# A change to a kernel

A Trainium2 kernel in Tile. Each change is traced through the code before it is run; then its result is given, and at the end why.

## The inputs

From the reference program:

~~~python
D_MODEL = 2048
BATCH = 1
SEQ = 256
DEPTH = 1
LRU_WIDTH = D_MODEL
LRU_BLOCKS = 16
LRU_BLOCK_DIM = LRU_WIDTH // LRU_BLOCKS
LRU_C = 8.0
CONV_WIDTH = 4
CONV_LEFT = 2
N_HEADS = 16
N_KV_HEADS = 4
HEAD_DIM = 128
GROUP = N_HEADS // N_KV_HEADS
ATTN_WIDTH = N_HEADS * HEAD_DIM
KV_WIDTH = N_KV_HEADS * HEAD_DIM
WINDOW = 128
BLOCK = 128
ROPE_THETA = 500000.0
ROT_DIM = HEAD_DIM // 4
NORM_EPS = 1e-6
IN_SPLITS = (LRU_WIDTH, LRU_WIDTH, ATTN_WIDTH, KV_WIDTH, KV_WIDTH, ATTN_WIDTH, D_MODEL, D_MODEL)
IN_WIDTH = sum(IN_SPLITS)
kernel_name = 'hybrid_rglru_swa_gqa_encoder_block'
_drawn_inputs = setup_inputs
def setup_inputs(seed: int = 0) -> dict:
    key = jax.random.key(seed)
    ks = jax.random.split(key, 16)
    def nrm(k, shape, fan_in):
        return jax.random.normal(k, shape, jnp.float32) * (fan_in ** -0.5)
    L = DEPTH
    x = jax.random.normal(ks[0], (BATCH, SEQ, D_MODEL), jnp.float32)
    norm_pre_w = 1.0 + 0.02 * jax.random.normal(ks[1], (L, D_MODEL), jnp.float32)
    w_in = nrm(ks[2], (L, D_MODEL, IN_WIDTH), D_MODEL)
    conv_w = nrm(ks[3], (L, CONV_WIDTH, LRU_WIDTH), CONV_WIDTH)
    conv_b = 0.01 * jax.random.normal(ks[4], (L, LRU_WIDTH), jnp.float32)
    lru_w_r = nrm(ks[5], (L, 2, LRU_BLOCKS, LRU_BLOCK_DIM, LRU_BLOCK_DIM), LRU_BLOCK_DIM)
    lru_b_r = 0.01 * jax.random.normal(ks[6], (L, 2, LRU_WIDTH), jnp.float32)
    lru_w_i = nrm(ks[7], (L, 2, LRU_BLOCKS, LRU_BLOCK_DIM, LRU_BLOCK_DIM), LRU_BLOCK_DIM)
    lru_b_i = 0.01 * jax.random.normal(ks[8], (L, 2, LRU_WIDTH), jnp.float32)
    a_c = jax.random.uniform(ks[9], (L, 2, LRU_WIDTH), jnp.float32, minval=0.9, maxval=0.999)
    sig = a_c ** (1.0 / LRU_C)
    lru_lambda = jnp.log(sig) - jnp.log1p(-sig)
    attn_sink = jax.random.normal(ks[10], (L, N_HEADS), jnp.float32)
    w_proj_a = nrm(ks[11], (L, LRU_WIDTH, D_MODEL), LRU_WIDTH)
    w_proj_b = nrm(ks[12], (L, ATTN_WIDTH, D_MODEL), ATTN_WIDTH)
    w_out = nrm(ks[13], (L, D_MODEL, D_MODEL), D_MODEL)
    norm_post_w = 1.0 + 0.02 * jax.random.normal(ks[14], (L, D_MODEL), jnp.float32)
    return {'x': x, 'norm_pre_w': norm_pre_w, 'w_in': w_in, 'conv_w': conv_w, 'conv_b': conv_b,
            'lru_w_r': lru_w_r, 'lru_b_r': lru_b_r, 'lru_w_i': lru_w_i, 'lru_b_i': lru_b_i,
            'lru_lambda': lru_lambda, 'attn_sink': attn_sink, 'w_proj_a': w_proj_a,
            'w_proj_b': w_proj_b, 'w_out': w_out, 'norm_post_w': norm_post_w}
def setup_inputs(seed=0):
    import zlib
    import numpy as np
    out = dict(_drawn_inputs(seed))
    spreads = {}
    factors = {'lru_b_r': 27.411, 'lru_b_i': 8.0, 'attn_sink': 8.0, 'norm_post_w': 11.267}
    for name, (base, spread) in spreads.items():
        noise = np.random.default_rng([zlib.crc32(name.encode()), seed]).standard_normal(out[name].shape)
        drawn = base * np.exp(spread * noise) if base else spread * noise
        out[name] = __import__('jax').numpy.asarray(drawn.astype(out[name].dtype))
    for name, factor in factors.items():
        out[name] = (out[name] * factor).astype(out[name].dtype)
    return out
~~~

## The kernel

This version passes the check below. Parts that the changes do not touch are left out, as marked.

~~~python
import numpy as np
from contextlib import ExitStack
import concourse.bass as bass
import concourse.tile as tile
from concourse import mybir
F32 = mybir.dt.float32
F32R = mybir.dt.float32r
AF = mybir.ActivationFunctionType
ALU = mybir.AluOpType
PSUM = bass.MemoryType.PSUM
P = 128
D = 2048
S = 256
KT = D // P
HEADS = 16
KV = 4
ROT = 32
EPS = 1e-6
UNITS = 29
CHAIN = 2
AWAY = 8
DECAY = 10
SPIN = 10
G = 1
LRU0 = 14
LRU_PACE = 24
XE = (41, 47, 52, 66)
XN = 16
HEAD0 = 5
HEADS_PACE = 3
X_SPREAD = (12, 0.88)
K_LATER = 14
YE = (8, 12, 18, 26)
TM1 = 12
FIRST = 8
ROWS = 10
U0, GL0, Q0, K0, V0, GA0, ML0, MA0 = 0, 2048, 4096, 6144, 6656, 7168, 9216, 11264
PV_NORM = 0
PV_CW = 16
PV_CB = PV_CW + 64
PV_BR = PV_CB + 16
PV_BI = PV_BR + 32
PV_LAM = PV_BI + 32
PV_SINK = PV_LAM + 32
PV_N = PV_SINK + 16
def wall_rows():
    quads = lambda m, *cs: [("quad", m, c, i) for c in cs for i in range(4)]
    blocks = lambda c, a: [("blk", "w_in", c + n * P, 0) for n in range(a, 16)]
    four = lambda c: [c + n * 512 for n in range(4)]
    keys = quads("w_in", U0, *four(ML0), *four(MA0), *four(Q0), K0, V0)
    keys += blocks(GL0, 0) + blocks(GA0, 0) + blocks(U0, 4)
    for m in ("w_proj_a", "w_proj_b", "w_out"):
        keys += quads(m, *four(0))
    return {k: n for n, k in enumerate(keys)}
SEVEN = {
    "p1": (0, 0, "r"), "p2": (0, 1, None), "q5": (1, 0, "r"), "n3": (1, 1, "q"),
    "n7": (1, 0, "q"), "n6": (0, 0, "q"), "q4": (0, 1, "q"),
}
LATE = {
    "p1": (0, 0, "r"), "n7": (1, 0, "n", (1, 1)), "p2": (0, 1, None), "q5": (1, 0, "r"),
    "n6": (1, 1, "r"), "n3": (1, 1, None), "q4": (0, 1, "r"),
}
GROUP = {"p1": "p", "p2": "p", "q5": "q", "n3": "q", "n7": "n", "n6": "n", "q4": "q4"}
BASE_AHEAD = 7
OE3 = -22
def body(ctx, tc, x, xT, wall, wlru, pvec, npost, ident_d, mask_d, rope_d, out):
    nc = tc.nc
    const = ctx.enter_context(tc.tile_pool(name="const", bufs=1))
    units = ctx.enter_context(tc.tile_pool(name="units", bufs=UNITS))
    chain = ctx.enter_context(tc.tile_pool(name="chain", bufs=CHAIN))
    ring = ctx.enter_context(tc.tile_pool(name="ring", bufs=3))
    small = ctx.enter_context(tc.tile_pool(name="small", bufs=2))
    away = ctx.enter_context(tc.tile_pool(name="away", bufs=1, space=bass.MemoryType.DRAM))
    psum = ctx.enter_context(tc.tile_pool(name="psum", bufs=4, space=PSUM))
    ctx.enter_context(tc.manual_schedule())
    def unit(name, dt=F32, shape=(P, 4, S)):
        return units.tile(list(shape), dt, tag="u", name=name)
    def bank(name, shape=(P, 2, S)):
        return psum.tile(list(shape), F32, tag="bg", name=name, bufs=4)
    def banks(name, shape=(P, 2, 2, S)):
        return psum.tile(list(shape), F32, tag="mm", name=name, bufs=2)
    def half_unit(name, tag, dt=F32, bufs=2):
        return small.tile([P, 2, S], dt, tag=tag, name=name, bufs=bufs)
    def pair_unit(name):
        return unit(name, F32R, (P, 2, 2, S))
    def tiny(name, n=2):
        return small.tile([P, n], F32, tag="tiny", name=name, bufs=24)
    def parts_of(h, l, src, cast=nc.scalar.copy):
        cast(h, src)
        nc.vector.tensor_tensor(l, src, h.bitcast(F32), ALU.subtract)
    def lag_parts(h, l, src):
        nc.scalar.copy(h, src)
        soon(lambda: nc.vector.tensor_tensor(l, src, h.bitcast(F32), ALU.subtract))
    def put_away(name, t):
        d = away.tile(list(t.shape), F32, tag=name, name=f"{name}_away")
        nc.sync.dma_start(d, t.bitcast(F32))
        return d
    def take_back(name, d, dt=F32, shape=(P, 4, S)):
        t = unit(name, dt, shape)
        nc.sync.dma_start(t.bitcast(F32), d)
        return t
    rows_of = wall_rows()
    steps, due = [], {}
    now = [0]
    def at(hs, fn):
        assert hs >= now[0], (hs, now[0])
        due.setdefault(hs, []).append(fn)
    first = {}
    def early(hs, fn):
        first[hs] = fn
    def soon(fn, d=1):
        at(now[0] + d, fn)
    raws, highs, lows = {}, {}, {}
    grow, grown, base, bases = {}, set(), {}, {}
    def raw_tile(i):
        return ring.tile([P, 2048], F32, tag="raw", name=f"raw{i}", bufs=3)
    def parts_tiles(i):
        highs[i], lows[i] = (ring.tile([P, 2048], F32R, tag=f"w{s}", name=f"w{s}{i}", bufs=3) for s in "hl")
    def fetch(i):
        if i >= len(steps) or i in raws or i in grown:
            return
        key = wall[rows_of[steps[i][0]]]
        if i in base:
            raws[i] = [unit(f"pair{i}_{h}", F32, (P, 1024)) for h in range(2)]
            for h, t in enumerate(raws[i]):
                sl = slice(h * 1024, (h + 1) * 1024)
# ... lines 127 to 129 left out
        if steps[i][2]:
            raws[i] = chain.tile([P, 2048], F32, tag="c", name=f"chain{i}")
        else:
            raws[i] = raw_tile(i)
        nc.sync.dma_start(raws[i], key)
    def pieces(i):
        if isinstance(raws[i], list):
            return [(slice(h * 1024, (h + 1) * 1024), t) for h, t in enumerate(raws[i])]
        return [(slice(0, 2048), raws[i])]
    def split(q, c=0, w=1024, cast=nc.scalar.copy):
        i, c = q // 2, q % 2 * 1024 + c
        if c == 0:
            parts_tiles(i)
        parts_of(highs[i][:, c:c + w], lows[i][:, c:c + w], raws[i][:, c:c + w], cast)
    def mm3(ps, wh, wl, xh, xl, start, stop):
        nc.tensor.matmul(ps, wh, xh, start=start, stop=False)
        nc.tensor.matmul(ps, wh, xl, start=False, stop=False)
        nc.tensor.matmul(ps, wl, xh, start=False, stop=stop)
    def add_pair(name, m, c, n, act, done):
        got = {}
        def half(j, h, wh, wl):
            if j == 0 and h == 0:
                got["ps"] = banks(name)
            ps = got["ps"][:, j]
            def row(wide, ks):
                for k in ks:
                    sl = slice(k * P, (k + 1) * P)
                    a = act[k // 2][:, k % 2]
                    if wide:
                        nc.tensor.matmul(ps, wh[:, sl], a, start=k == 0, stop=k == KT - 1)
                    else:
                        nc.tensor.matmul(ps[:, 1], wl[:, sl], a[:, 0], start=False, stop=False)
            if h == 0:
                row(True, range(12))
            else:
                row(True, range(12, KT - 1))
                row(False, range(KT))
                row(True, range(KT - 1, KT))
            if j == 1 and h == 1:
                soon(lambda: done(got["ps"]))
        return [(("blk", m, c + (n + j) * P, 0), lambda h, wh, wl, j=j: half(j, h, wh, wl), None) for j in range(2)]
    def total(dst, ps):
        t = half_unit("total", "lo", F32, 1)
        nc.scalar.copy(t, ps[:, :, 1])
        soon(lambda: nc.vector.tensor_tensor(dst, ps[:, :, 0], t, ALU.add))
    def add_rows(name, m, c, act, done, spare=False, last=False):
        got, held = [], []
        def products(t, g, low, js, w):
            ts = slice(t * P, (t + 1) * P)
            for j in js:
                k = 4 * g + j
                a = act[k // 2][:, k % 2, :, ts]
                for m in range(1 if low else 2):
                    nc.tensor.matmul(got[t], a[:, m], w[:, j * 512:(j + 1) * 512], start=k == 0 and m == 0 and not low, stop=low and k == KT - 1)
        def half(g, h, wh, wl):
            if g == 0 and h == 0:
                if spare:
                    got.extend(bank(f"{name}{t}", (P, 512)) for t in range(2))
                else:
                    ps = banks(name, (P, 2, 512))
                    got.extend(ps[:, t] for t in range(2))
            apart = last and g >= 2
            for t in range(1 if apart else 2):
                products(t, g, False, range(3) if h == 0 else range(3, 4), wh)
            if h == 1:
                for t in range(1 if apart else 2):
                    products(t, g, True, range(4), wl)
                if apart:
                    held.extend([(1, g, False, range(4), wh), (1, g, True, range(4), wl)])
            if g == 3 and h == 1:
                if last:
                    done(0, got[0])
                    for a in held:
                        products(*a)
                    done(1, got[1])
                else:
                    soon(lambda: [done(t, got[t]) for t in range(2)])
        return [(("quad", m, c, g), lambda h, wh, wl, g=g: half(g, h, wh, wl), None) for g in range(4)]
    warm = const.tile([P, 1], F32, name="warm")
    eps = const.tile([P, 1], F32, name="eps")
    ones = const.tile([P, P], F32, name="ones")
# ... lines 211 to 215 left out
    for _ in range(SPIN):
        nc.tensor.matmul(spin[:, 0:P], ones, ones, start=True, stop=True)
    pv = const.tile([P, PV_N], F32, name="pv")
    nc.scalar.dma_start(pv, pvec)
    norm = lambda k: pv[:, PV_NORM + k:PV_NORM + k + 1]
    ident = const.tile([P, P], F32, name="ident")
    mask = const.tile([P, 2, S], F32, name="mask")
    rope = const.tile([P, 2, 2, ROT], F32, name="rope")
    rbc = const.tile([P, S], F32, name="rbc")
    xt = [unit(f"xT{i}") for i in range(4)]
    xs = []
# ... lines 227 to 237 left out
    def scale_x(i, j):
        if j % 2 == 0:
            xs.append(pair_unit(f"xs{2 * i + j // 2}"))
        h, l = xs[-1][:, j % 2, 0], xs[-1][:, j % 2, 1]
        nc.scalar.activation(h, xt[i][:, j], AF.Copy, scale=norm(4 * i + j))
        nc.vector.scalar_tensor_tensor(l, xt[i][:, j], norm(4 * i + j), h.bitcast(F32), ALU.mult, ALU.subtract)
# ... lines 244 to 251 left out
    def square(i):
        sq[i] = unit(f"sq{i}")
        nc.scalar.activation(sq[i], xt[i], AF.Square)
    def sq_add(i):
        nc.vector.tensor_tensor(sq[0], sq[0], sq.pop(i), ALU.add)
    def row_sum():
        a = sq[0]
        nc.vector.tensor_tensor(a[:, 0:2], a[:, 0:2], a[:, 2:4], ALU.add)
        nc.vector.tensor_tensor(a[:, 0], a[:, 0], a[:, 1], ALU.add)
    def row_scale():
        rps = bank("rps")
        nc.tensor.matmul(rps[:, 0], ones, sq.pop(0)[:, 0], start=True, stop=True)
        nc.scalar.activation(rbc, rps[:, 0], AF.Sqrt, scale=1.0 / D, bias=eps)
        nc.vector.reciprocal(rbc, rbc)
    xn = []
    def weigh(i):
        for j in range(4):
            nc.scalar.activation(xt[i][:, j], xt[i][:, j], AF.Copy, scale=norm(4 * i + j))
    def normal(i):
        t = xt[i]
        nc.vector.tensor_tensor(t, t, rbc.unsqueeze(1).to_broadcast([P, 4, S]), ALU.mult)
    def xn_parts(i):
        for j in range(2):
            a = pair_unit(f"xn{2 * i + j}")
            xn.append(a)
            parts_of(a[:, :, 0], a[:, :, 1], xt[i][:, 2 * j:2 * j + 2])
# ... lines 278 to 285 left out
        at(i, lambda i=i: square(i))
# ... lines 287 to 290 left out
    rtok = const.tile([P, 2], F32, name="rtok")
    def token_scale():
        for t in range(2):
            dg = small.tile([P, P], F32, tag="diag", name=f"diag{t}", bufs=1)
            nc.vector.tensor_tensor(dg, rbc[:, t * P:(t + 1) * P], ident, ALU.mult)
            nc.scalar.activation(dg, dg, AF.Copy, accum_out=rtok[:, t:t + 1])
    at(ROWS + 3, token_scale)
    at(6, lambda: nc.sync.dma_start(ident, ident_d))
    def load_tables():
        nc.sync.dma_start(mask, mask_d)
        nc.sync.dma_start(rope, rope_d)
    at(20, load_tables)
    ups = []
    def u_quad(g, h, wh, wl):
        if g == 0 and h == 0:
            ups.extend(banks(f"u_ps{b}") for b in range(2))
        for j in (2 * h, 2 * h + 1):
            k = 4 * g + j
            a = xs[k // 2][:, k % 2]
            for n, (w, m) in enumerate(((wh, 0), (wh, 1), (wl, 0))):
                for b in range(4):
                    sl = slice(j * 512 + b * P, j * 512 + (b + 1) * P)
                    nc.tensor.matmul(ups[b // 2][:, b % 2, 0], w[:, sl], a[:, m], start=k == 0 and n == 0, stop=k == KT - 1 and n == 2)
    steps += [(("quad", "w_in", U0, g), lambda h, wh, wl, g=g: u_quad(g, h, wh, wl), None) for g in range(4)]
    upads = {}
    def upad_tile(n):
        upads[n] = unit(f"up{n}")
        return upads[n][:, 0:2]
    def scaled(dst, ps):
        nc.vector.tensor_tensor(dst, ps, rbc.unsqueeze(1).to_broadcast([P, 2, S]), ALU.mult)
    def evac_quad(n):
        scaled(upad_tile(n), ups[n // 2][:, :, 0])
    at(ROWS + 1, lambda: evac_quad(0))
    at(ROWS + 1, lambda: evac_quad(2))
    cpos = const.tile([P, 32], F32, name="cpos")
    cneg = const.tile([P, 32], F32, name="cneg")
    lam = pv[:, PV_LAM:PV_LAM + 32]
    ab, e, den, s2, pl, rl = (const.tile([P, 32], F32, name=f"sp_{n}") for n in ("ab", "e", "den", "s2", "pl", "rl"))
    horner = lambda n: lambda: nc.vector.scalar_tensor_tensor(pl, pl, 1.0 / n, s2, ALU.add, ALU.mult)
    for i, fn in enumerate([
        lambda: nc.vector.scalar_tensor_tensor(ab, lam, -1.0, lam, ALU.mult, ALU.max),
        lambda: nc.scalar.activation(e, ab, AF.Exp, scale=-1.0),
        lambda: nc.vector.tensor_scalar(den, e, 2.0, None, ALU.add),
        lambda: nc.vector.reciprocal(den, den),
        lambda: nc.vector.tensor_tensor(e, e, den, ALU.mult),
        lambda: nc.vector.tensor_tensor(s2, e, e, ALU.mult),
        lambda: nc.vector.tensor_scalar(pl, s2, 1.0 / 19, None, ALU.mult),
        *(horner(n) for n in (17, 15, 13, 11, 9, 7, 5, 3)),
        lambda: nc.vector.scalar_tensor_tensor(pl, pl, 1.0, e, ALU.add, ALU.mult),
        lambda: nc.vector.tensor_scalar(rl, lam, -8.0, 0.0, ALU.mult, ALU.max),
        lambda: nc.vector.scalar_tensor_tensor(cpos, pl, 16.0, rl, ALU.mult, ALU.add),
        lambda: nc.vector.tensor_scalar(cneg, cpos, -1.0, None, ALU.mult),
    ]):
        at(DECAY + i // 2, fn)
    sgl, sga = [], []
    ya, yb = [None] * 8, [None] * 8
    def lru_pair(n, b):
        v = {}
        def load():
            v["raw"] = unit(f"lraw{n}", F32, (P, 1024))
            nc.sync.dma_start(v["raw"], wlru[n // 2])
        def weights():
            v["wh"] = unit(f"lwh{n}", F32R, (P, 1024))
            v["wl"] = unit(f"lwl{n}", F32R, (P, 1024))
            lag_parts(v["wh"], v["wl"], v.pop("raw"))
        taps = lambda j: pv[:, PV_CW + (n + j) * 4:PV_CW + (n + j) * 4 + 4]
        def centre(j):
            if j == 0:
                v["u"] = upads[n][:, 2:4]
            cb = pv[:, PV_CB + n + j:PV_CB + n + j + 1]
            nc.scalar.activation(v["u"][:, j], upads[n][:, j], AF.Identity, scale=taps(j)[:, 2:3], bias=cb)
        def conv(j):
            up, u, cw = upads[n][:, j], v["u"][:, j], taps(j)
            for tap in (0, 1, 3):
                a, b = max(0, 2 - tap), min(S, S + 2 - tap)
                nc.vector.scalar_tensor_tensor(u[:, a:b], up[:, a + tap - 2:b + tap - 2], cw[:, tap:tap + 1], u[:, a:b], ALU.mult, ALU.add)
            if j == 1:
                upads.pop(n)
        def u_parts():
            v["uh"] = half_unit(f"uh{n}", "ph", F32R, 1)
            v["ul"] = half_unit(f"ul{n}", "pl", F32R, 1)
            lag_parts(v["uh"], v["ul"], v["u"])
        def gates(j):
            for d in range(2):
                ps = v["g", j, d] = bank(f"gate{n}_{j}{d}")
                for g in range(2):
                    c = j * 512 + (2 * g + d) * P
                    mm3(ps[:, g], v["wh"][:, c:c + P], v["wl"][:, c:c + P], v["uh"][:, j], v["ul"][:, j], True, True)
        def sigmoids(j):
            if j == 0:
                v["gr"] = unit(f"gr{n}")
                v["gi"] = unit(f"gi{n}")
            for d in range(2):
                ps = v.pop(("g", j, d))
                b = d * 16 + n + j
                nc.scalar.activation(v["gr"][:, 2 * d + j], ps[:, 0], AF.Sigmoid, bias=pv[:, PV_BR + b:PV_BR + b + 1])
                nc.scalar.activation(v["gi"][:, 2 * d + j], ps[:, 1], AF.Sigmoid, bias=pv[:, PV_BI + b:PV_BI + b + 1])
        def gated():
            for d in range(2):
                nc.vector.tensor_tensor(v["gi"][:, 2 * d:2 * d + 2], v["gi"][:, 2 * d:2 * d + 2], v["u"], ALU.mult)
        def decays(key, f, c, d):
            if d == 0:
                v[key] = unit(f"{key}{n}")
            for j in range(2):
                b = d * 16 + n + j
                nc.scalar.activation(v[key][:, 2 * d + j], v["gr"][:, 2 * d + j], f, scale=c[:, b:b + 1])
        def scale1():
            nc.vector.scalar_tensor_tensor(v["th"], v["gr"], 1.0, v["th"], ALU.add, ALU.mult)
        def scans():
            a, h, b = v["a"], v["gr"], v["gi"]
            for j in range(2):
                nc.vector.tensor_tensor_scan(h[:, j], a[:, j], b[:, j], 0.0, ALU.mult, ALU.add)
                nc.vector.tensor_tensor_scan(h[:, 2 + j, ::-1], a[:, 2 + j, ::-1], b[:, 2 + j, ::-1], 0.0, ALU.mult, ALU.add)
        def gate_out():
            h = v["gr"]
            y = sgl[n // 4][:, n % 4:n % 4 + 2]
            nc.vector.tensor_tensor(h[:, 0:2], h[:, 0:2], h[:, 2:4], ALU.add)
            nc.vector.tensor_tensor(y, h[:, 0:2], y, ALU.mult)
            v.clear()
        at(max(b - 4, 7), load)
        for d, fn in (
            (-1, lambda: [centre(j) for j in range(2)]), (0, lambda: conv(0)), (1, lambda: conv(1)), (2, weights), (3, u_parts),
            (6, lambda: gates(0)), (7, lambda: gates(1)), (7, lambda: sigmoids(0)), (8, lambda: sigmoids(1)),
            (9, lambda: decays("th", AF.Tanh, cpos, 0)), (9, lambda: decays("th", AF.Tanh, cpos, 1)), (9, gated),
            (10, lambda: decays("a", AF.Exp, cneg, 0)), (11, lambda: decays("a", AF.Exp, cneg, 1)),
            (11, lambda: nc.scalar.activation(v["gr"], v["a"], AF.Square)), (12, scale1),
            (13, lambda: nc.scalar.activation(v["th"], v["th"], AF.Sqrt)),
            (16, lambda: nc.vector.tensor_tensor(v["gi"], v["gi"], v["th"], ALU.mult)),
            (17, scans), (19, gate_out),
        ):
            at(b + d + (G if d > 5 else 0), fn)
    def silu_evac(units_list, n):
        def done(ps):
            if n % 4 == 0:
                units_list.append(unit(f"sg{n}"))
            dst = units_list[n // 4][:, n % 4:n % 4 + 2]
            sg = half_unit(f"sig{n}", "p")
            total(dst, ps)
            soon(lambda: nc.scalar.activation(sg, dst, AF.Sigmoid), 2)
            soon(lambda: nc.vector.tensor_tensor(dst, dst, sg, ALU.mult), 3)
        return done
    def u_evac(n):
        return lambda ps: total(upad_tile(n), ps)
    tm, sm, ms, whole = {}, {}, {}, {}
    def gate_take(units_of, c, t, ps, scale=1.0):
        if c not in units_of:
            units_of[c] = unit(f"mg{c}", F32, (P, 2, 512))
        nc.scalar.activation(units_of[c][:, t], ps, AF.Sigmoid, scale=scale)
        if units_of is tm and c in (0, 3):
            return
        name = "sm" if units_of is sm else "tm"
        written[name, c] = written.get((name, c), 0) + 1
        if written[name, c] == 2:
            soon(lambda: gone.update({(name, c): put_away(f"{name}{c}", units_of.pop(c))}), AWAY)
    gone, written = {}, {}
    def gate_evac(units_of, c, scaled=False):
        return lambda t, ps: gate_take(units_of, c, t, ps, rtok[:, t:t + 1] if scaled else 1.0)
    kv = {}
    def add_heads(name, col, then, act=None, later=0):
        v = {}
        def evac(t, ps):
            if t == 0:
                v["t"] = unit(f"{name}t", F32, (P, 2, 512))
            nc.scalar.activation(v["t"][:, t], ps, AF.Copy, scale=1.0 if act is None else rtok[:, t:t + 1])
            if t == 1:
                soon(rotate, 1 + later)
                soon(flip, 3 + later)
                for q in range(2):
                    soon(lambda q=q: part(q), 4 + q + later)
        def rotate():
            r = v["t"].rearrange("p t (h d) -> p t h d", h=4)
            both = small.tile([P, 2, 2, 4, ROT], F32, tag="lo", name=f"{name}r", bufs=1)
            c, m = both[:, 0], both[:, 1]
            table = lambda i, a, b: rope[:, :, i, a:b].unsqueeze(2).to_broadcast([P, 2, 4, b - a])
            half = ROT // 2
            nc.vector.tensor_tensor(m[:, :, :, 0:half], r[:, :, :, half:ROT], table(1, 0, half), ALU.mult)
            nc.vector.tensor_tensor(m[:, :, :, half:ROT], r[:, :, :, 0:half], table(1, half, ROT), ALU.mult)
            nc.vector.tensor_tensor(c, r[:, :, :, 0:ROT], table(0, 0, ROT), ALU.mult)
            nc.vector.tensor_tensor(r[:, :, :, 0:ROT], c, m, ALU.add)
        def flip():
            turned = banks(f"{name}p")
            for q in range(2):
                v[q] = turned[:, q]
                for j in range(2):
                    n = 2 * q + j
                    for t in range(2):
                        nc.tensor.transpose(v[q][:, j, t * P:(t + 1) * P], v["t"][:, t, n * P:(n + 1) * P], ident)
        def part(q):
            if q == 0:
                v["h"], v["l"] = unit(f"{name}h", F32R), unit(f"{name}l", F32R)
            lag_parts(v["h"][:, 2 * q:2 * q + 2], v["l"][:, 2 * q:2 * q + 2], v[q])
            if q == 1:
                then(v["h"], v["l"])
                v.clear()
        return add_rows(f"{name}_", "w_in", col, act or xn, evac, act is not None)
    steps += add_heads("k", K0, lambda h, l: kv.update(kh=h, kl=l), xs, K_LATER)
    def v_evac(t, ps):
        if t == 0:
            kv["vh"], kv["vl"] = (unit(f"v{s}", F32R, (P, 2, 512)) for s in "hl")
        vh, vl = kv["vh"][:, t], kv["vl"][:, t]
        nc.scalar.activation(vh, ps, AF.Copy, scale=rtok[:, t:t + 1])
        nc.vector.scalar_tensor_tensor(vl, ps, rtok[:, t:t + 1], vh.bitcast(F32), ALU.mult, ALU.subtract)
    steps += add_rows("v_", "w_in", V0, xs, v_evac)
    def spread(plain, woven, start, every):
        plain, at_ = list(plain), [start + int(n // 2 * 2 * every) for n in range(len(woven))]
        for n, i in reversed(list(enumerate(at_))):
            plain.insert(i, woven[n])
        assert at_[-1] <= len(plain) - len(woven), (at_, len(plain))
        return plain
    def add_seven(name, m, cols, left, take, seven=SEVEN):
        ps, t = {}, {}
        order = list(seven)
        late = order.index("n7") < order.index("n3")
        def half(op, s, h, wh, wl):
            fresh = op in ("p1", "q5", "n7", "q4")
            if fresh and s == 0 and h == 0:
                ps[GROUP[op]] = bank(f"{name}{op}", (P, 512))
            d = ps[GROUP[op]]
            for low, js in ((False, range(3)),) if h == 0 else ((False, range(3, 4)), (True, range(4))):
                for j in js:
                    k = 4 * s + j
                    for n, x in enumerate(left(op, k)[:1 if low else 2]):
                        nc.tensor.matmul(d, x, (wl if low else wh)[:, j * 512:(j + 1) * 512], start=fresh and k == 0 and n == 0 and not low, stop=low and k == 7, skip_group_check=not fresh)
            if s == 1 and h == 1:
                soon(lambda: after(op, d))
        def scrap(n):
            if n // 2 not in t:
                t[n // 2] = unit(f"{name}t{n}", F32, (P, 2, 512))
            return t[n // 2][:, n % 2]
        def after(op, d):
            tt = nc.vector.tensor_tensor
            if op == "p1":
                t["p1"] = scrap(0)
                nc.scalar.copy(t["p1"], d)
            elif op == "p2":
                take(0, 0, d)
            elif op == "q5":
                t["q5"] = scrap(1)
                nc.scalar.copy(t["q5"], d)
            elif op == ("n7" if late else "n3"):
                t["x"] = scrap(2)
                nc.scalar.copy(t["x"], d)
            elif op == "n3":
                tt(t["x"], d, t["x"], ALU.add)
                soon(lambda x=t["x"]: take(0, 1, x))
            elif op == "n7":
                tt(t["x"], t["x"], d, ALU.subtract)
            elif op == "n6":
                w = t["w"] = scrap(3)
                tt(w, d, t["p1"], ALU.subtract)
                if late:
                    tt(t["x"], w, t["x"], ALU.subtract)
                else:
                    tt(t["x"], t["x"], w, ALU.add)
                tt(t["q5"], t["q5"], w, ALU.add)
                soon(lambda x=t["x"], y=t["q5"]: [take(0, 1, x) if not late else None, take(1, 1, y)])
            else:
                tt(t["w"], d, t["w"], ALU.subtract)
                soon(lambda w=t["w"]: take(1, 0, w))
                t.clear()
        out = []
        for op, (c, r, key, *first_load) in seven.items():
            for i in range(2):
                for c0, r0 in first_load:
                    bases[("quad", m, cols[c], 2 * r + i), (name, key, i)] = ("quad", m, cols[c0], 2 * r0 + i)
                out.append((("quad", m, cols[c], 2 * r + i), lambda h, wh, wl, op=op, i=i: half(op, i, h, wh, wl), key and (name, key, i)))
        return out
    def sums(name, y, keep=None):
        fm = lambda r, c, n: y[2 * c + n][:, :, r * P:(r + 1) * P]
        eight = lambda u: u.rearrange("p a (b c) -> p (a b) c", c=P)
        e, out = {}, {}
        def less(d, a, b):
            e[d] = e[b] if isinstance(b, str) else eight(unit(f"{name}{d}"))
            for n in range(2):
                f = [e[o][:, 4 * n:4 * n + 4] if isinstance(o, str) else fm(*o, n) for o in (a, b)]
                nc.vector.tensor_tensor(e[d][:, 4 * n:4 * n + 4], *f, ALU.subtract)
        def split_of(d):
            h, l = (unit(f"{name}{d}{s}", F32R, (P, 8, P)) for s in "hl")
            lag_parts(h, l, e[d])
            out[d] = (h, l)
        def when(hs, gap=2):
            for (d, a, b), n in zip((("e1", (1, 0), (1, 1)), ("e2", (0, 0), "e1"), ("e4", (0, 1), "e2"), ("e3", (1, 0), (0, 0))), hs):
                at(n, lambda d=d, a=a, b=b: less(d, a, b))
                if keep is not None:
                    at(n + 3, lambda d=d: keep.update({d: put_away(f"{name}{d}", e[d])}))
                at(n + gap, lambda d=d: split_of(d))
            at(hs[2] + 4, lambda: [e.pop(d) for d in ("e1", "e2", "e4")])
            at(hs[3] + 4, lambda: e.pop("e3"))
        return out, when
    def lefts(pairs, e):
        of = {"p1": (0, 0), "p2": (0, 1), "q4": (1, 1), "q5": "e1", "n3": "e4", "n7": "e3", "n6": "e2"}
        def left(op, k):
            o = of[op]
            if isinstance(o, str):
                return [a[:, k] for a in e[o]]
            k += 8 * o[1]
            return [pairs[k // 2][:, k % 2, m, o[0] * P:(o[0] + 1) * P] for m in range(2)]
        return left
    kept = {}
    xe, xe_when = sums("xe", xt, kept)
    xe_when(XE)
    plain = []
    gl_pair = lambda c: add_pair(f"gl{2 * c}", "w_in", GL0, 2 * c, xn, silu_evac(sgl, 2 * c))
    ga_pair = lambda c: add_pair(f"ga{2 * c}", "w_in", GA0, 2 * c, xn, silu_evac(sga, 2 * c))
    u_pair = lambda c: add_pair(f"u{2 * c}", "w_in", U0, 2 * c, xn, u_evac(2 * c))
    for c in range(8):
        plain += gl_pair(c) + ga_pair(c) + (u_pair(c + 2) if c < 6 else [])
    for c in range(8):
        lru_pair(2 * c, LRU0 + LRU_PACE * c)
    def head(hd, qh, ql, b):
        g, j = hd // 4, hd % 4
        sk = pv[:, PV_SINK + hd:PV_SINK + hd + 1]
        ts = [slice(t * P, (t + 1) * P) for t in range(2)]
        v = {}
        def scores():
            v["sc"] = bank(f"sc{hd}")
            for t in range(2):
                mm3(v["sc"][:, t], qh[:, j, ts[t]], ql[:, j, ts[t]], kv["kh"][:, g], kv["kl"][:, g], True, True)
        def expo():
            p = v["p"] = half_unit(f"p{hd}", "p")
            sc = v.pop("sc")
            m, nm, es = tiny(f"m{hd}"), tiny(f"nm{hd}"), tiny(f"es{hd}")
            dn = v["dn"] = tiny(f"dn{hd}")
            for t in range(2):
                nc.vector.tensor_tensor_reduce(p[:, t], sc[:, t], mask[:, t], P ** -0.5, sk, ALU.add, ALU.max, m[:, t:t + 1])
            nc.vector.tensor_scalar(nm, m, -1.0, None, ALU.mult)
            v["nm"], v["es"] = nm, es
        def powers():
            p, nm, es, dn = v["p"], v["nm"], v["es"], v["dn"]
            for t in range(2):
                nc.scalar.activation(p[:, t], p[:, t], AF.Exp, bias=nm[:, t:t + 1], accum_out=dn[:, t:t + 1])
            nc.scalar.activation(es, nm, AF.Exp, bias=sk)
        def normalise():
            dn, rd = v["dn"], tiny(f"rd{hd}")
            nc.vector.tensor_tensor(dn, dn, v["es"], ALU.add)
            nc.vector.reciprocal(rd, dn)
            for t in range(2):
                nc.scalar.activation(v["p"][:, t], v["p"][:, t], AF.Copy, scale=rd[:, t:t + 1])
        def flip():
            v["pt"] = bank(f"pt{hd}")
            for kt in range(2):
                for t in range(2):
                    nc.tensor.transpose(v["pt"][:, kt, ts[t]], v["p"][:, t, ts[kt]], ident)
        def p_parts():
            v["h"] = half_unit(f"ph{hd}", "ph", F32R, 1)
            v["l"] = half_unit(f"pl{hd}", "pl", F32R, 1)
            lag_parts(v["h"], v["l"], v.pop("pt"))
        def values():
            v["o"] = bank(f"o{hd}")
            ks = slice(g * P, (g + 1) * P)
            for kt in range(2):
                mm3(v["o"][:, 0], kv["vh"][:, kt, ks], kv["vl"][:, kt, ks], v["h"][:, kt], v["l"][:, kt], kt == 0, kt == 1)
        def gate_out():
            y = sga[g][:, j]
            nc.vector.tensor_tensor(y, v["o"][:, 0], y, ALU.mult)
            v.clear()
        for d, fn in ((0, scores), (1, expo), (2, powers), (3, normalise), (5, flip), (6, p_parts), (8, values), (9, gate_out)):
            at(b + d, fn)
    ended = []
    def heads(g):
        def then(h, l):
            b = max(now[0] + HEAD0, ended[-1] if ended else 0)
            for j in range(4):
                head(4 * g + j, h, l, b + HEADS_PACE * j)
            ended.append(b + 4 * HEADS_PACE)
        return then
    def take_pa(c, t, d):
        g = tm[c][:, t]
        nc.vector.tensor_tensor(g, d, g, ALU.mult)
    def take_pb(c, t, d):
        g = sm[c][:, t]
        nc.vector.tensor_tensor(g, d, g, ALU.mult)
        nc.vector.tensor_tensor(g, tm[c][:, t], g, ALU.add)
        if t == 1:
            held = {}
            soon(lambda: ms_flip(c, held), 3)
            for q in range(2):
                soon(lambda q=q: ms_part(c, q, held), 4 + q)
    def ms_flip(c, held):
        for q in range(2):
            held[q] = bank(f"ms_ps{c}{q}")
            for j in range(2):
                n = 2 * q + j
                for t in range(2):
                    nc.tensor.transpose(held[q][:, j, t * P:(t + 1) * P], sm[c][:, t, n * P:(n + 1) * P], ident)
    def ms_part(c, q, held):
        a = pair_unit(f"ms{2 * c + q}")
        ms[2 * c + q] = a
        if q == 0:
            whole[c] = unit(f"mw{c}")
        w = whole[c][:, 2 * q:2 * q + 2]
        nc.scalar.copy(w, held.pop(q))
        lag_parts(a[:, :, 0], a[:, :, 1], w)
    def branch(name, m, y, take):
        pairs = {}
        def rows(q):
            a = pairs[q] = pair_unit(f"{name}y{q}")
            lag_parts(a[:, :, 0], a[:, :, 1], y[q // 2][:, q % 2 * 2:q % 2 * 2 + 2])
        def when(hs):
            for q in range(8):
                at(hs + q, lambda q=q: rows(q))
        def chunk(c):
            return add_rows(f"{name}{c}_", m, c * 512, pairs, lambda t, d: take(c, t, d))
        return pairs, when, chunk
    for c in range(4):
        at(LRU0 + LRU_PACE * (2 * c + 1) + 23 + AWAY // 2, lambda c=c: gone.update({("ya", c): put_away(f"ya{c}", sgl[c])}))
    for i in range(4):
        plain += add_heads(f"q{i}", Q0 + i * 512, heads(i))
    woven, again = [], [{}, {}, {}]
    for name, base_of, cs, sums_of, units_of in (("ml", ML0, (1, 2), xe, tm), ("mb", MA0, (2, 3), again[0], sm), ("ma", MA0, (0, 1), again[1], sm), ("mc", ML0, (0, 3), again[2], tm)):
        take = lambda t, j, d, cs=cs, units_of=units_of: gate_take(units_of, cs[j], t, d)
        woven += add_seven(name, "w_in", [base_of + c * 512 for c in cs], lefts(xn, sums_of), take)
    steps += spread(plain, woven, *X_SPREAD)
    def sums_back(r):
        def back(d, n):
            whole = take_back(f"e{r}{d}", kept[d], F32, (P, 8, P))
            def parts():
                h, l = (unit(f"e{r}{d}{s}", F32R, (P, 8, P)) for s in "hl")
                lag_parts(h, l, whole)
                again[r][d] = (h, l)
            at(n - 7, parts)
        for d, n in (("e1", 4), ("e4", 6), ("e3", 8), ("e2", 10)):
            n = 2 * steps.index(woven[14 * (r + 1) + n])
            at(n - 16, lambda d=d, n=n: back(d, n))
    for r in range(3):
        sums_back(r)
    y_back = {}
    pa, pa_when, pa_chunk = branch("pa", "w_proj_a", y_back, take_pa)
    pb, pb_when, pb_chunk = branch("pb", "w_proj_b", sga, take_pb)
    ye, ye_when = sums("ye", y_back)
    plain = [st for c in (0, 1) for st in pa_chunk(c)]
    b = 2 * len(steps)
    pb_first = pb_chunk(0)
    plain += pb_first + [st for c in (1, 2, 3) for st in pb_chunk(c)]
    pa_when(b - 4)
    for c in range(4):
        at(b - 14 + c, lambda c=c: y_back.update({c: take_back(f"yb{c}", gone["ya", c])}))
    ye_when([b + n for n in YE])
    woven = add_seven("pa", "w_proj_a", [3 * 512, 2 * 512], lefts(pa, ye), lambda t, j, d: take_pa(3 - j, t, d))
    steps += spread(plain, woven, 2, 1.3)
    for c in range(4):
        at(2 * steps.index(plain[8 + 4 * c]) + 2, lambda c=c: sm.update({c: take_back(f"sm{c}", gone["sm", c], F32, (P, 2, 512))}))
    for c, hs in ((1, b + TM1), (2, 2 * steps.index(woven[9]))):
        at(hs, lambda c=c: tm.update({c: take_back(f"tm{c}", gone["tm", c], F32, (P, 2, 512))}))
    pb_when(2 * steps.index(pb_first[0]) - 4)
    npt, xr, yw = {}, {}, {}
    so = [const.tile([P, 4], F32, name=f"so{t}") for t in range(2)]
    bias = [const.tile([P, 1], F32, name=f"ob{t}") for t in range(2)]
    halves = [slice(h * 1024, (h + 1) * 1024) for h in range(2)]
    def load_norm(h):
        npt[h] = unit(f"np{h}", F32, (P, 1024))
        nc.sync.dma_start(npt[h], npost[:, halves[h]])
        for t in range(2):
            yw[t, h] = unit(f"yw{t}{h}", F32, (P, 1024))
    def load_x(t):
        for h in range(2):
            xr[t, h] = unit(f"xr{t}{h}", F32, (P, 1024))
            nc.sync.dma_start(xr[t, h], x[t * P:(t + 1) * P, halves[h]])
    summed = [0, 0]
    def take_o(c, t, d):
        cs = slice((c % 2) * 512, (c % 2 + 1) * 512)
        junk = small.tile([P, 512], F32, tag="p", name=f"junk{c}{t}", bufs=2)
        sums, bb, n = so[t], bias[t], summed[t]
        summed[t] += 1
        nc.scalar.activation(junk, d, AF.Square, accum_out=sums[:, n:n + 1])
        if n == 3:
            nc.scalar.activation(bb, sums[:, 3:4], AF.Sqrt, scale=1.0 / D, bias=bb)
        nc.vector.tensor_tensor(yw[t, c // 2][:, cs], d, npt[c // 2][:, cs], ALU.mult)
        if n == 2:
            nc.vector.tensor_tensor(sums[:, 0:1], sums[:, 0:1], sums[:, 1:2], ALU.add)
            nc.vector.tensor_tensor(sums[:, 0:1], sums[:, 0:1], sums[:, 2:3], ALU.add)
            nc.vector.tensor_scalar(bb, sums[:, 0:1], 1.0 / D, EPS, ALU.mult, ALU.add)
        if n == 3:
            nc.vector.reciprocal(bb, bb)
            for q in range(4):
                cs = slice((q % 2) * 512, (q % 2 + 1) * 512)
                y = yw[t, q // 2][:, cs]
                nc.vector.scalar_tensor_tensor(y, y, bb, xr[t, q // 2][:, cs], ALU.mult, ALU.add)
                eng = nc.sync if q % 2 == 0 or t == 0 else nc.scalar
                eng.dma_start(out[t * P:(t + 1) * P, q * 512:(q + 1) * 512], y)
    at(2 * len(steps) + 2, lambda: nc.scalar.activation(warm, eps, AF.Sqrt))
    oe, oe_when = sums("oe", whole)
    seven = add_seven("o", "w_out", [0, 512], lefts(ms, oe), lambda t, j, d: take_o(j, t, d), LATE)
    p1, n7, p2, q5, n6, n3, q4 = [seven[i:i + 2] for i in range(0, 14, 2)]
    o2, o3 = (add_rows(f"o{c}_", "w_out", c * 512, ms, lambda t, d, c=c: take_o(c, t, d), c == 3, c == 3) for c in (2, 3))
    pb3 = steps[-4:]
    del steps[-4:]
    weave = lambda a, b: [st for pair in zip(a, b) for st in pair]
    steps += weave(pb3, p1 + n7)
    b = 2 * len(steps)
    steps += weave(o2[:2], p2) + o2[2:] + q5 + o3[:2] + n6 + n3[:1] + o3[2:3] + n3[1:] + q4 + o3[3:]
    oe_when([b + 6, b + 9, b + 12, b + OE3], 1)
    for h in range(2):
        at(b + 1 + 3 * h, lambda h=h: load_norm(h))
        at(2 * len(steps) - 7, lambda h=h: load_x(h))
    def low(i):
        for sl, t in pieces(i):
            nc.vector.tensor_tensor(lows[i][:, sl], t, highs[i][:, sl].bitcast(F32), ALU.subtract)
        if i in grow:
            n = grow[i]
            raws[n] = raws[i]
            nc.gpsimd.dma_start(raws[n], wall[rows_of[steps[n][0]]], accum_op=ALU.add)
    def ahead(i):
        if i < len(steps):
            parts_tiles(i)
            for sl, t in pieces(i):
                nc.scalar.copy(highs[i][:, sl], t)
            (early if i == len(steps) - 1 else at)(now[0] + 1, lambda: low(i))
    tail = {}
    for i, (row, _, key) in enumerate(steps):
        if key:
            if (row, key) in bases:
# ... lines 803 to 806 left out
            tail[key] = i
    for i, (_, half, _) in enumerate(steps):
        for h in range(2):
            now[0] = hs = 2 * i + h
            if h == 0:
                fetch(i + 3)
                if i + BASE_AHEAD in base:
                    fetch(i + BASE_AHEAD)
            if hs in first:
                first.pop(hs)()
            if hs < FIRST:
                split(hs + 4)
            for fn in due.pop(hs, ()):
                fn()
            if hs >= FIRST and h == 0:
                ahead(i + 2)
            half(h, highs[i], lows[i])
    while due:
        now[0] += 1
        for fn in due.pop(now[0], ()):
            fn()
def pack_weights(w):
    loads = []
    for kind, m, c, i in wall_rows():
        if kind == "quad":
            a = w[m].reshape(4, 4, P, -1)[i, :, :, c:c + 512].transpose(1, 0, 2)
        else:
            a = w[m].reshape(KT, P, -1)[:, :, c:c + P].transpose(1, 0, 2)
        loads.append(a.reshape(P, 2048))
    g = np.stack([w["lru_w_r"], w["lru_w_i"]]).reshape(2, 2, 8, 2, P, P)
    return np.stack(loads), g.transpose(2, 4, 3, 0, 1, 5).reshape(8, P, 1024)
def tables():
    t = np.arange(S)
    dist = np.abs(t[:, None] - t[None, :])
    mask = np.where(dist <= 128, 0.0, -1e30).astype(np.float32).reshape(2, P, S).transpose(1, 0, 2)
    inv = np.float32(500000.0) ** (-np.arange(0, ROT, 2, dtype=np.float32) / np.float32(ROT))
    ang = (inv[:, None] * t[None, :].astype(np.float32)).astype(np.float64)
    c, s = np.cos(ang), np.sin(ang)
    rope = np.stack([np.concatenate([c, c]), np.concatenate([-s, s])]).astype(np.float32)
    rope = rope.reshape(2, ROT, 2, P).transpose(3, 2, 0, 1)
    return np.eye(P, dtype=np.float32), np.ascontiguousarray(mask), np.ascontiguousarray(rope)
def kernel(**inputs):
# ... lines 849 to 878 left out
    args = [nc.dram_tensor(k, a.shape, mybir.dt.from_np(a.dtype), kind="ExternalInput").ap() for k, a in arrays.items()]
    args.append(nc.dram_tensor("out_dram", (S, D), F32, kind="ExternalOutput").ap())
# ... lines 881 to 886 left out
~~~

## The check

Each version is built for the chip and then run in the instruction-level simulator with its race detector on. The run must end, and the outputs must be finite and agree with the reference within bounds. A version can fail by a data race, a semaphore race, a deadlock, NaN or inf, wrong values, a read of memory that it has not written, or a refusal by the build. The simulator fills memory that was never written with NaN and refuses most reads of bytes that still belong to an earlier tile. Tile gives a tile its slot at its first write; tiles of one tag take their slots in the order in which the code first writes them, while other ready work may be reordered; a deadlock over slots is found when the kernel is built.

## Change 1, to the kernel above

~~~diff
--- before.py
+++ after.py
@@ -29,7 +29,6 @@
 HEAD0 = 5
 HEADS_PACE = 3
 X_SPREAD = (12, 0.88)
-K_LATER = 14
 YE = (8, 12, 18, 26)
 TM1 = 12
 FIRST = 8
@@ -419,12 +418,12 @@
             (17, scans), (19, gate_out),
         ):
             at(b + d + (G if d > 5 else 0), fn)
-    def silu_evac(units_list, n):
+    def silu_evac(units_list, n, late=False):
         def done(ps):
             if n % 4 == 0:
                 units_list.append(unit(f"sg{n}"))
             dst = units_list[n // 4][:, n % 4:n % 4 + 2]
-            sg = half_unit(f"sig{n}", "p")
+            sg = unit(f"sig{n}", F32, (P, 2, S)) if late else half_unit(f"sig{n}", "p")
             total(dst, ps)
             soon(lambda: nc.scalar.activation(sg, dst, AF.Sigmoid), 2)
             soon(lambda: nc.vector.tensor_tensor(dst, dst, sg, ALU.mult), 3)
@@ -436,7 +435,7 @@
         if c not in units_of:
             units_of[c] = unit(f"mg{c}", F32, (P, 2, 512))
         nc.scalar.activation(units_of[c][:, t], ps, AF.Sigmoid, scale=scale)
-        if units_of is tm and c in (0, 3):
+        if units_of is sm and c < 2:
             return
         name = "sm" if units_of is sm else "tm"
         written[name, c] = written.get((name, c), 0) + 1
@@ -446,17 +445,18 @@
     def gate_evac(units_of, c, scaled=False):
         return lambda t, ps: gate_take(units_of, c, t, ps, rtok[:, t:t + 1] if scaled else 1.0)
     kv = {}
-    def add_heads(name, col, then, act=None, later=0):
+    def add_heads(name, col, then):
         v = {}
         def evac(t, ps):
-            if t == 0:
+            if "t" not in v:
                 v["t"] = unit(f"{name}t", F32, (P, 2, 512))
-            nc.scalar.activation(v["t"][:, t], ps, AF.Copy, scale=1.0 if act is None else rtok[:, t:t + 1])
-            if t == 1:
-                soon(rotate, 1 + later)
-                soon(flip, 3 + later)
+            nc.scalar.copy(v["t"][:, t], ps)
+            v["n"] = v.get("n", 0) + 1
+            if v["n"] == 2:
+                soon(rotate)
+                soon(flip, 3)
                 for q in range(2):
-                    soon(lambda q=q: part(q), 4 + q + later)
+                    soon(lambda q=q: part(q), 4 + q)
         def rotate():
             r = v["t"].rearrange("p t (h d) -> p t h d", h=4)
             both = small.tile([P, 2, 2, 4, ROT], F32, tag="lo", name=f"{name}r", bufs=1)
@@ -482,15 +482,15 @@
             if q == 1:
                 then(v["h"], v["l"])
                 v.clear()
-        return add_rows(f"{name}_", "w_in", col, act or xn, evac, act is not None)
-    steps += add_heads("k", K0, lambda h, l: kv.update(kh=h, kl=l), xs, K_LATER)
+        return evac if col is None else add_rows(f"{name}_", "w_in", col, xn, evac)
+    for c in (0, 3):
+        steps += add_rows(f"ml{c}_", "w_in", ML0 + c * 512, xs, gate_evac(tm, c, True), c == 0)
     def v_evac(t, ps):
-        if t == 0:
+        if "vh" not in kv:
             kv["vh"], kv["vl"] = (unit(f"v{s}", F32R, (P, 2, 512)) for s in "hl")
         vh, vl = kv["vh"][:, t], kv["vl"][:, t]
-        nc.scalar.activation(vh, ps, AF.Copy, scale=rtok[:, t:t + 1])
-        nc.vector.scalar_tensor_tensor(vl, ps, rtok[:, t:t + 1], vh.bitcast(F32), ALU.mult, ALU.subtract)
-    steps += add_rows("v_", "w_in", V0, xs, v_evac)
+        nc.scalar.copy(vh, ps)
+        nc.vector.tensor_tensor(vl, ps, vh.bitcast(F32), ALU.subtract)
     def spread(plain, woven, start, every):
         plain, at_ = list(plain), [start + int(n // 2 * 2 * every) for n in range(len(woven))]
         for n, i in reversed(list(enumerate(at_))):
@@ -560,7 +560,7 @@
         eight = lambda u: u.rearrange("p a (b c) -> p (a b) c", c=P)
         e, out = {}, {}
         def less(d, a, b):
-            e[d] = e[b] if isinstance(b, str) else eight(unit(f"{name}{d}"))
+            e[d] = e[b] if keep is None and isinstance(b, str) else eight(unit(f"{name}{d}"))
             for n in range(2):
                 f = [e[o][:, 4 * n:4 * n + 4] if isinstance(o, str) else fm(*o, n) for o in (a, b)]
                 nc.vector.tensor_tensor(e[d][:, 4 * n:4 * n + 4], *f, ALU.subtract)
@@ -572,10 +572,11 @@
             for (d, a, b), n in zip((("e1", (1, 0), (1, 1)), ("e2", (0, 0), "e1"), ("e4", (0, 1), "e2"), ("e3", (1, 0), (0, 0))), hs):
                 at(n, lambda d=d, a=a, b=b: less(d, a, b))
                 if keep is not None:
-                    at(n + 3, lambda d=d: keep.update({d: put_away(f"{name}{d}", e[d])}))
+                    at(n + AWAY, lambda d=d: keep.update({d: put_away(f"{name}{d}", e[d])}))
                 at(n + gap, lambda d=d: split_of(d))
-            at(hs[2] + 4, lambda: [e.pop(d) for d in ("e1", "e2", "e4")])
-            at(hs[3] + 4, lambda: e.pop("e3"))
+            gap += AWAY if keep is not None else 2
+            at(hs[2] + gap, lambda: [e.pop(d) for d in ("e1", "e2", "e4")])
+            at(hs[3] + gap, lambda: e.pop("e3"))
         return out, when
     def lefts(pairs, e):
         of = {"p1": (0, 0), "p2": (0, 1), "q4": (1, 1), "q5": "e1", "n3": "e4", "n7": "e3", "n6": "e2"}
@@ -591,10 +592,10 @@
     xe_when(XE)
     plain = []
     gl_pair = lambda c: add_pair(f"gl{2 * c}", "w_in", GL0, 2 * c, xn, silu_evac(sgl, 2 * c))
-    ga_pair = lambda c: add_pair(f"ga{2 * c}", "w_in", GA0, 2 * c, xn, silu_evac(sga, 2 * c))
+    ga_pair = lambda c: add_pair(f"ga{2 * c}", "w_in", GA0, 2 * c, xn, silu_evac(sga, 2 * c, c > 5))
     u_pair = lambda c: add_pair(f"u{2 * c}", "w_in", U0, 2 * c, xn, u_evac(2 * c))
     for c in range(8):
-        plain += gl_pair(c) + ga_pair(c) + (u_pair(c + 2) if c < 6 else [])
+        plain += gl_pair(c) + (ga_pair(c) + u_pair(c + 2) if c < 6 else [])
     for c in range(8):
         lru_pair(2 * c, LRU0 + LRU_PACE * c)
     def head(hd, qh, ql, b):
@@ -695,11 +696,17 @@
     for c in range(4):
         at(LRU0 + LRU_PACE * (2 * c + 1) + 23 + AWAY // 2, lambda c=c: gone.update({("ya", c): put_away(f"ya{c}", sgl[c])}))
     for i in range(4):
-        plain += add_heads(f"q{i}", Q0 + i * 512, heads(i))
+        plain += add_heads(f"q{i}", Q0 + i * 512, heads(i)) + (ga_pair(i + 4) if i > 1 else [])
     woven, again = [], [{}, {}, {}]
-    for name, base_of, cs, sums_of, units_of in (("ml", ML0, (1, 2), xe, tm), ("mb", MA0, (2, 3), again[0], sm), ("ma", MA0, (0, 1), again[1], sm), ("mc", ML0, (0, 3), again[2], tm)):
-        take = lambda t, j, d, cs=cs, units_of=units_of: gate_take(units_of, cs[j], t, d)
-        woven += add_seven(name, "w_in", [base_of + c * 512 for c in cs], lefts(xn, sums_of), take)
+    gates = lambda units_of, *cs: lambda t, j, d: gate_take(units_of, cs[j], t, d)
+    k_evac = add_heads("k", None, lambda h, l: kv.update(kh=h, kl=l))
+    for name, cols_of, sums_of, take in (
+        ("ml", (ML0 + 512, ML0 + 1024), xe, gates(tm, 1, 2)),
+        ("kv", (K0, V0), again[0], lambda t, j, d: (k_evac, v_evac)[j](t, d)),
+        ("mb", (MA0 + 1024, MA0 + 1536), again[1], gates(sm, 2, 3)),
+        ("ma", (MA0, MA0 + 512), again[2], gates(sm, 0, 1)),
+    ):
+        woven += add_seven(name, "w_in", cols_of, lefts(xn, sums_of), take)
     steps += spread(plain, woven, *X_SPREAD)
     def sums_back(r):
         def back(d, n):
@@ -728,9 +735,9 @@
     ye_when([b + n for n in YE])
     woven = add_seven("pa", "w_proj_a", [3 * 512, 2 * 512], lefts(pa, ye), lambda t, j, d: take_pa(3 - j, t, d))
     steps += spread(plain, woven, 2, 1.3)
-    for c in range(4):
+    for c in (2, 3):
         at(2 * steps.index(plain[8 + 4 * c]) + 2, lambda c=c: sm.update({c: take_back(f"sm{c}", gone["sm", c], F32, (P, 2, 512))}))
-    for c, hs in ((1, b + TM1), (2, 2 * steps.index(woven[9]))):
+    for c, hs in ((0, b), (3, b + 2), (1, b + TM1), (2, 2 * steps.index(woven[9]))):
         at(hs, lambda c=c: tm.update({c: take_back(f"tm{c}", gone["tm", c], F32, (P, 2, 512))}))
     pb_when(2 * steps.index(pb_first[0]) - 4)
     npt, xr, yw = {}, {}, {}
~~~

### Trace

1. Hunks in order.
 - `K_LATER` goes.
 - `silu_evac` gains `late`, which draws `sg` from tag "u" (29 slots) instead of small tag "p" (2).
 - `gate_take` now keeps only sm0 and sm1 resident; tm0 and tm3 go to DRAM.
 - `add_heads` loses `act` and `later`, and counts its two evacuations with `v["n"]`.
 - Steps 4..11 become ML column blocks 0 and 3 on `xs`, scaled by `rtok`. `v_evac` becomes unscaled.
 - `less` gives e1, e2 and e4 separate units when `keep` is set. The put-away moves to n+8 and the pops move.
 - The ga6 and ga7 pairs move behind q2 and q3.
 - The woven groups become ml(1,2), kv, mb(2,3), ma(0,1).
 - Take-backs: sm only for 2 and 3, tm for all four.

2. Values of K and V. `lefts(xn, ...)` uses normalised x, so the missing `rtok` is correct. The ML blocks use `xs`, unnormalised, and keep `rtok[:, t:t+1]`. `token_scale` writes `rtok` at hs 13, and the first evacuation is at 16. The rows `("quad","w_in",K0/V0/ML0...)` all exist in `wall_rows`. Scales are consistent.

3. Call order inside the seven. `take(0,0)` comes at p2, then `take(0,1)` and `take(1,1)` at n6, then `take(1,0)` at q4. K is j=0: two calls, t=0 then t=1, and `v["n"] == 2` fires after both. V is j=1 and begins at t=1; `if "vh" not in kv` creates the tiles on whichever call is first. V reads SBUF scrap, K reads PSUM on ScalarE and then scrap. All legal.

4. Are K and V ready for head 0? Plain has 60 steps and woven has 56. Woven pair k stands before plain[12+int(1.76k)], and 59 <= 60 meets the assertion. The last kv step is 12+34+27 = 73, hs 147. q0 ends at plain 43, step 93, hs 187; `then` runs at 193 and scores at 198. `kv["kh"]` is filled from hs 147, V by 149. Closed by `b = max(now[0] + HEAD0, ...)`.

5. Tag "lo" has one slot. `total` writes it on ScalarE in one hs and its VectorE reader is queued one hs later, so a `rotate` queued between them would wait for ever. K: n6 ends at step 70, hs 141; `after` 142, take 143, rotate 144. ga5 ends at plain 33, step 71, hs 143, so its `total` is also at 144. Which is first? `soon(rotate)` is appended while `due[143]` is walked; the pair's `soon(done)` is appended afterwards by `half`. Rotate precedes the copy, and the add is at 145. A narrow meeting, but the queue order resolves it.

6. The other rotations: q0 189, q2 221, q3 249. Totals: gl7 168/169, ga6 228/229, ga7 256/257. None meets another.

7. xe sums. e1, e2, e4, e3 are made at 41, 47, 52, 66 and stored at 49, 55, 60, 74. Would e2 at 47 overwrite e1 before 49? No: with `keep` set, `less` takes a new unit. Pops come at 52+10 = 62 and 66+10 = 76, after the stores. The first reload, for kv e1 (woven 18, step 57, hs 114), is at 98, after 49. For `oe`, gap is 1, so the pop is at hs[2]+3 after a split at +1 and its lag at +2, and e3's pop is likewise late enough.

8. Tag "u" around xe, at hs 55: xt 2, xn 8, e1/e2/e4 parts 6, raw e2 and e4 2, sgl0 and sga0 2, LRU pair 1 gr/gi/th/a 4, up4 and up6 2, scrap 1. That is 27 of 29. At 58: xt 2, xn 8, parts 6, e4 raw 1, sg 2, gr 1, up 2, scrap 1, tm1 1, lraw 1 = 25. At 65, 26. It fits.

9. Late "u" occupancy. q3 ends at plain 57, step 123, hs 247. At 255: xn 8 (ga7 ends at 255), K/V 4, yb 4, sga 4, sm0 and sm1 2, scrap 1, q3 parts 2, pa pairs 0..3 4 = 29. At 256 the eight xn units fall free before tm0 and pair 4.

10. hs 266: pa pairs 8, yb 4, e 1, scrap 1, tm0 and tm3 2, sga 4, sm 2, K/V 4, q parts 2, plus the e1 high part = 29. The low part comes at 267. Is it in front of head 15's scores, also 267? Those scores were appended at 253, the low part at 266, so kh, kl, qh, ql have their last reads first. The count drops to 26.

11. hs 271: pairs 8, yb 4, e1 and e2 parts 4, e 1, scrap 1, tm 3, sga 4, sm 2, vh and vl 2 = 29. The next new unit is at 276, after the last `values` (275) and the last read of pairs 0..3 (275). At 287: 4 pa pairs, 6 sum parts, scrap 1, tm 3, sga 1, sm 2, pb 8 = 25. The count never exceeds 29.

12. sga3. ga7's product is finished at 259. Head 12 multiplies at 258+9 = 267 and head 14 at 273. ga6's is done at 231. `pb` rows start at 280 and the last gate_out is at 276. The late `sg` sits in "u" at 230 and at 258, where occupancy is below 29, so the two "p" slots stay with the heads.

13. PSUM. ml0 uses "bg" and ml3 "mm", first written at hs 16 after `evac_quad` at 11. K's flip at 146 takes "mm" after ga5's last read (145), and the next pair at 148 takes the other slot. q3's flip at 251 takes q3's own freed slot while ga7 has the other. Heads hold at most 3 of "bg" and the seven hold one: 4 of 4. Each bank tile is whole, so no two engines meet in one without a dependency; the Trainium skill's PSUM page warns that same-bank same-quadrant access collides, and Tile orders such pairs.

14. Stored gates. tm0 and tm3 are stored at 24 and 32 and read back at 256 and 258, with their uses at 268 and 272. sm0 and sm1 stay in `sm`, since `gate_take` returns before the pop; sm2 and sm3 come back as before. All keys of `gone` exist.

15. fetch and the `bases` lines are partly left out; the seven's row pattern and keys are generic in the column, so the printed part shows no new dependence.

16. No fault found. The riskiest places are the full "u" pool at 255, 266 and 271, and the "lo" meeting at 144. The first fits by count and by `due` order; the second closes with `soon(rotate)` being queued in front of ga5's `done`. The forecast is a pass, with a slot deadlock as the leftover risk.

Verdict before the run: it passes the check (chance of passing: 80 in 100).

### Result

The version passed the check.

## Why change 1 passed

A near version deadlocked:

~~~text
DeadlockException: Deadlock detected!
Tile yee1l_5645 (needed by I-5677, InstTensorTensor from kernel.py::92) is waiting for a slot of tag 'u' of pool 'units' (bufs=29); all of that tag's slots are held by kh_3348, kl_3349, mg0_4433, mg1_5195, pat0_5612, pay0_5294, pay1_5320, pay2_5341, pay3_5375, pay4_5410, pay5_5443, pay6_5482, pay7_5511, q3h_5552, q3l_5553, sg0_1005, sg12_3658, sg4_1748, sg8_2732, tm0_5412, tm3_5484, vh_3146, vl_3147, yb0_5087, yb1_5108, yb2_5118, yb3_5141, yee1_5608, yee1h_5644.
If the tiles on a line above must be live at the same time, raise bufs= for their tag or give some of them another tag.
  line 888, in kernel: with tile.TileContext(nc) as tc:
~~~

From that version to this one:

~~~diff
--- before.py
+++ after.py
@@ -419,10 +419,10 @@
         ):
             at(b + d + (G if d > 5 else 0), fn)
-    def silu_evac(units_list, n):
+    def silu_evac(units_list, n, late=False):
         def done(ps):
             if n % 4 == 0:
                 units_list.append(unit(f"sg{n}"))
             dst = units_list[n // 4][:, n % 4:n % 4 + 2]
-            sg = half_unit(f"sig{n}", "p")
+            sg = unit(f"sig{n}", F32, (P, 2, S)) if late else half_unit(f"sig{n}", "p")
             total(dst, ps)
             soon(lambda: nc.scalar.activation(sg, dst, AF.Sigmoid), 2)
@@ -593,8 +593,8 @@
     plain = []
     gl_pair = lambda c: add_pair(f"gl{2 * c}", "w_in", GL0, 2 * c, xn, silu_evac(sgl, 2 * c))
-    ga_pair = lambda c: add_pair(f"ga{2 * c}", "w_in", GA0, 2 * c, xn, silu_evac(sga, 2 * c))
+    ga_pair = lambda c: add_pair(f"ga{2 * c}", "w_in", GA0, 2 * c, xn, silu_evac(sga, 2 * c, c > 5))
     u_pair = lambda c: add_pair(f"u{2 * c}", "w_in", U0, 2 * c, xn, u_evac(2 * c))
     for c in range(8):
-        plain += gl_pair(c) + ga_pair(c) + (u_pair(c + 2) if c < 6 else [])
+        plain += gl_pair(c) + (ga_pair(c) + u_pair(c + 2) if c < 6 else [])
     for c in range(8):
         lru_pair(2 * c, LRU0 + LRU_PACE * c)
@@ -697,5 +697,5 @@
         at(LRU0 + LRU_PACE * (2 * c + 1) + 23 + AWAY // 2, lambda c=c: gone.update({("ya", c): put_away(f"ya{c}", sgl[c])}))
     for i in range(4):
-        plain += add_heads(f"q{i}", Q0 + i * 512, heads(i))
+        plain += add_heads(f"q{i}", Q0 + i * 512, heads(i)) + (ga_pair(i + 4) if i > 1 else [])
     woven, again = [], [{}, {}, {}]
     gates = lambda units_of, *cs: lambda t, j, d: gate_take(units_of, cs[j], t, d)
~~~

The deciding place is tag `u` when `split_of("e1")` of `ye` runs. `lag_parts` writes its high part at half-step 266 and its low part at 267. At 266 all 29 slots are live, and the near version's message lists the same set: `kh`, `kl`, `q3h`, `q3l`, `vh`, `vl`, eight `pay`, four `yb`, four `sg`, two `mg`, `tm0`, `tm3`, `pat0`, `yee1`, `yee1h`.

In the passing version `(ga_pair(i + 4) if i > 1 else [])` puts ga7 behind q3, and `ga_pair(c) + u_pair(c + 2) if c < 6` takes ga6 and ga7 out of the early loop. q3 then ends at half-step 247, `then` runs at 253, and head 15's `scores` falls at 267. It was registered at 253, before the low part (266), so it is issued first. The last reads of four units precede the request, and 26 slots are held after it.

In the near version q3 closes the list: it ends at 255, and head 15's scores fall at 275. The low part at 267 asks for a thirtieth slot. Its wait likely blocks the VectorE work that the heads need before `kh` and `q3h` can be released.

The deciding rule, its first part from the check's description: a slot is given at first write, in code order, and freed only after its tile's last use, read or write.

On a chip. No chip run of this version is shown, and a pass in the simulator leaves that open.

The trace in hindsight. The forecast was right. Step 10 decided it: its 29 units at 266 are the message's list, and it closes the next request with the order inside 267, where the scores appended at 253 precede the low part appended at 266. Recounted: 29 less four K and q3 parts, plus one, gives 26. Steps 9, 11 and 14 and the step positions in step 4 also recount correctly.

Four steps misplace the K and V evacuations. `take` is called as `take(t, j, d)`, so `take(0, 1, x)` is V's t=0: V begins at t=0, not at t=1 as step 3 says. K's second evacuation is `take(1, 0, w)`, which follows q4 and not n6. q4 ends at half-step 147, so that evacuation is at 149, the rotation at 150, the flip at 152, and `kv["kh"]` is set at 154. Step 5 therefore errs in placing the rotation at 144, step 13 in placing the flip at 146, and step 4 in saying that `kh` is filled from 147. The meeting on tag `lo` at 144, repeated in step 16, does not occur: the nearest uses by `total` are ga5's at 144 and 145 and the last u pair's at 152 and 153. The conclusions stand, because 154 is before head 0's scores at 198. Step 6 leaves out q1's rotation, at 205, which meets no `total`. Step 12 gives no count for its "occupancy is below 29"; at 258 the count is 26. Step 15 rests on left-out lines of `fetch`. The pass settles, for the build and simulator, the doubt over the full pool.

To carry over. When a change reorders projection steps in a kernel whose slot pool is full, recount the pool at each new first write and check that the last readers of the units to be freed are issued before that write, down to the order of calls within one half-step.
